# A change to a kernel

A Trainium2 kernel in Tile. Each change is traced through the code before it is run; then its result is given, and at the end why.

## The inputs

From the reference program:

~~~python
D_MODEL = 1024
BATCH = 1
SEQ = 512
DEPTH = 1
HEAD_DIM = 64
BLOCK = 128
EPS = 1e-6
NEG_INF = -1e30
SWA_Q_HEADS = 8
SWA_KV_HEADS = 2
SWA_WINDOW = 128
DIL_PATTERNS = ((128, 1), (512, 4), (2048, 16))
N_DIL = 3
DIL_HEADS = 4
SSM_GROUP = 16
SSM_GROUPS = 32
SSM_WIDTH = SSM_GROUP * SSM_GROUPS
SSM_STATE = 64
DT_MIN = 1e-3
DT_MAX = 1e-1
N_BRANCH = 3
FFN_DIM = 2816
CONV_WIDTH = 3
A_Q = SWA_Q_HEADS * HEAD_DIM
A_KV = SWA_KV_HEADS * HEAD_DIM
B_Q = N_DIL * DIL_HEADS * HEAD_DIM
B_KV = DIL_HEADS * HEAD_DIM
GATE_W = N_BRANCH * D_MODEL
IN_SPLITS = (A_Q, A_KV, A_KV, B_Q, B_KV, B_KV, SSM_WIDTH, GATE_W)
IN_WIDTH = A_Q + 2 * A_KV + B_Q + 2 * B_KV + SSM_WIDTH + GATE_W
kernel_name = "hybrid_swa_dilated_s5_gated_block"
~~~

The reference program's inputs, by name, type and shape:

~~~text
x: float32 [1, 512, 1024]
norm_mix: float32 [1, 1024]
w_in: float32 [1, 1024, 5632]
attn_sinks: float32 [1, 8]
ssm_lambda_re: float32 [1, 32, 64]
ssm_lambda_im: float32 [1, 32, 64]
ssm_log_dt: float32 [1, 32]
ssm_b_re: float32 [1, 32, 64, 16]
ssm_b_im: float32 [1, 32, 64, 16]
ssm_c_re: float32 [1, 32, 16, 64]
ssm_c_im: float32 [1, 32, 16, 64]
ssm_d: float32 [1, 512]
w_glu: float32 [1, 512, 512]
b_glu: float32 [1, 512]
w_branch_a: float32 [1, 512, 1024]
w_branch_b: float32 [1, 256, 1024]
w_branch_c: float32 [1, 512, 1024]
w_out: float32 [1, 1024, 1024]
norm_ffn: float32 [1, 1024]
w_up: float32 [1, 1024, 5632]
conv_w: float32 [1, 3, 5632]
conv_b: float32 [1, 5632]
w_down: float32 [1, 2816, 1024]
norm_final: float32 [1024]
~~~

## The kernel

This version passes the check below. Parts that the changes do not touch are left out, as marked.

~~~python
import math
from contextlib import ExitStack
import concourse.bass as bass
import concourse.tile as tile
from concourse import mybir
from concourse._compat import with_exitstack
from concourse.masks import make_identity
F32 = mybir.dt.float32
F32R = mybir.dt.float32r
I32 = mybir.dt.int32
AF = mybir.ActivationFunctionType
ALU = mybir.AluOpType
AX = mybir.AxisListType
NWARM = 32
AUX_FIRST = (20, 33, 35)
T = 512
DM = 1024
KD = DM // 128
NT = T // 128
FF = 2816
NF = FF // 128
EPS = 1e-6
NEG = -1e30
SCALE = 0.125
C_QA, C_KA, C_VA, C_QD, C_KD, C_VD, C_U, C_G = 0, 512, 640, 768, 1536, 1792, 2048, 2560
# ... lines 26 to 32 left out
):
    nc = tc.nc
    V, S, G, PE, SY = nc.vector, nc.scalar, nc.gpsimd, nc.tensor, nc.sync
    ctx.enter_context(tc.manual_schedule())
    const = ctx.enter_context(tc.tile_pool(name="const", bufs=1))
    st = ctx.enter_context(tc.tile_pool(name="st", bufs=4))
    hp_ = ctx.enter_context(tc.tile_pool(name="hT", bufs=1))
    yp = ctx.enter_context(tc.tile_pool(name="y8k", bufs=3))
    sl = ctx.enter_context(tc.tile_pool(name="sl", bufs=46))
    dr = ctx.enter_context(tc.tile_pool(name="dr", bufs=2, space=bass.MemoryType.DRAM))
    psp = ctx.enter_context(tc.tile_pool(name="psp", bufs=2, space=bass.MemoryType.PSUM))
    PSB = {"mm": 2, "sc": 2, "pt": 2, "o": 2}
    def slot(shape, dt=F32, name="s"):
        return sl.tile(shape, dt, tag="s", name=name)
    def y8(shape, dt=F32, name="y"):
        return yp.tile(shape, dt, tag="y8", name=name)
    def bank(tag, shape=(128, 512), name=None):
        return psp.tile(list(shape), F32, tag=tag, bufs=PSB[tag], name=name or tag)
    def cst(shape, name, dt=F32):
        return const.tile(shape, dt, name=name)
    def copy_act(o, i, scale=None):
        if scale is None:
            S.activation(o, i, AF.Copy)
        else:
            S.activation(o, i, AF.Copy, scale=scale)
    class Chunk:
        def __init__(self, loads, pieces):
            self.loads, self.defs, self.p = loads, pieces, {}
            self.own = pieces[0][2] is not None
        def load(self):
            self.raw = st.tile([128, 2048], F32, tag="raw", bufs=2, name="raw")
            for dst, src in self.loads:
                SY.dma_start(dst(self.raw), src)
        def split(self, i, hi_eng=None, lo_eng=None):
            shape, pairs, mk = self.defs[i]
            hi, lo = (mk or piece)(shape, "whi"), (mk or piece)(shape, "wlo")
            for view, src in pairs:
                r = src(self.raw)
                if hi_eng is None:
                    copy_act(view(hi), r)
                else:
                    hi_eng.tensor_copy(view(hi), r)
                (lo_eng or V).tensor_tensor(view(lo), r, view(hi).bitcast(F32), op=ALU.subtract)
            self.p[i] = (hi, lo)
    def piece(shape, tag):
        return st.tile(shape, F32R, tag=tag, name=tag)
    def full(t):
        return t
    def cols(w, c0, nl=1):
        def v(r):
            return r[:, :].rearrange("p (k n) -> p k n", n=256)
        wv = w.rearrange("(k p) n -> p k n", p=128)
        n = KD // nl
        c = Chunk([(lambda r, i=i: v(r)[:, i * n:i * n + n, :], wv[:, i * n:i * n + n, c0:c0 + 256])
                   for i in range(nl)],
                  [([128, 4, 256], [(lambda t: t[:, :, :], lambda r, i=i: v(r)[:, 4 * i:4 * i + 4, :])], None)
                   for i in range(2)])
        c.get = lambda k, a: tuple(t[:, k % 4, a * 128:a * 128 + 128] for t in c.p[k // 4])
        return c
    def qcols(w, cc):
        def v(r):
            return r[:, :].rearrange("p (k g n) -> p k g n", g=2, n=128)
        def src(r, i, j):
            return v(r)[:, 4 * i:4 * i + 4].rearrange("p k g (j d) -> p k j g d", j=2)[:, :, j, :, :]
        loads = []
        for g in range(2):
            c0 = C_QA + g * 256 + cc * 128
            loads.append((lambda r, g=g: v(r)[:, :, g, :],
                          w.rearrange("(k p) n -> p k n", p=128)[:, :, c0:c0 + 128]))
        c = Chunk(loads, [([128, 4, 2, 2, 64],
# ... lines 103 to 106 left out
    def rows(nk, n, loads):
        pc = 1024 // nk
        def v(r):
            return r[:, :].rearrange("p (k n) -> p k n", n=n)
        c = Chunk([(lambda r, d=d: d(v(r)), s) for d, s in loads],
                  [([128, nk, pc], [(lambda t: t[:, :, :], lambda r, i=i: v(r)[:, :, i * pc:(i + 1) * pc])], None)
                   for i in range(n // pc)])
        def get(k, a):
            o = a * 128 % pc
            return tuple(t[:, k, o:o + 128] for t in c.p[a * 128 // pc])
        c.get = get
        return c
    def krows(w, k0, nk, c0, mk=None):
        def v(r):
            return r[:, 0:nk * 512].rearrange("p (k n) -> p k n", n=512)
        c = Chunk([(v, w.rearrange("(k p) n -> p k n", p=128)[:, k0:k0 + nk, c0:c0 + 512])],
                  [([128, 2, 512], [(lambda t: t[:, :, :], lambda r, i=i: v(r)[:, 2 * i:2 * i + 2, :])], None)
                   for i in range(nk // 2)] if mk is None else
                  [([128, 1, 512], [(lambda t: t[:, :, :], lambda r, i=i: v(r)[:, i:i + 1, :])], mk)
                   for i in range(nk)])
        n = 2 if mk is None else 1
        c.get = lambda k: tuple(t[:, k % n, :] for t in c.p[k // n])
        return c
    def mm3(ps, w, xh, xl, first, last):
        wh, wl = w
        PE.matmul(ps, wh, xh, start=first, stop=False)
        PE.matmul(ps, wh, xl, start=False, stop=False)
        PE.matmul(ps, wl, xh, start=False, stop=last)
    def mm3m(ps, xh, xl, w, first, last):
        wh, wl = w
        PE.matmul(ps, xh, wh, start=first, stop=False)
        PE.matmul(ps, xh, wl, start=False, stop=False)
        PE.matmul(ps, xl, wh, start=False, stop=last)
    def tile_mm(ps, w, c, nk, act, o=slice(0, T)):
        for k in range(nk):
            xh, xl = act(k)
            mm3(ps[:, o], w.get(k, c), xh[:, o], xl[:, o], k == 0, k == nk - 1)
# ... lines 144 to 147 left out
    def add(chunk, fn):
        units.append((chunk, fn))
        return len(units) - 1
    def before(u, *fns):
        plan.setdefault(u, []).extend(fns)
    def run(first, live):
        order, start, last = [], [], {}
        for u, (c, _) in enumerate(units):
            if id(c) not in last:
                order.append(c)
                start.append(u)
            last[id(c)] = u
        state = {"loaded": 1, "live": live}
        done = [0] * len(order)
        done[0] = len(first.defs)
        def load_to(n):
            while state["loaded"] < min(n, len(order)):
                order[state["loaded"]].load()
                state["loaded"] += 1
# ... lines 167 to 204 left out
    def emit(fn):
        if deferring[0]:
            queue.append(fn)
        else:
            fn()
    def pump(n):
        for _ in range(min(n, len(queue))):
            queue.pop(0)()
    def ts(o, i, s1, op0, s2=None, op1=None):
        if op1 is None:
            emit(lambda: V.tensor_scalar(o, i, s1, None, op0=op0))
        else:
            emit(lambda: V.tensor_scalar(o, i, s1, s2, op0=op0, op1=op1))
        return o
    def stt(o, a, s, b, op0, op1):
        emit(lambda: V.scalar_tensor_tensor(o, a, s, b, op0=op0, op1=op1))
        return o
    def tt(o, a, b, op, eng=None):
        emit(lambda: (eng or V).tensor_tensor(o, a, b, op=op))
        return o
    mhalf, epsv = cst([128, 1], "mhalf"), cst([128, 1], "epsv")
    V.memset(mhalf, -0.5)
    V.memset(epsv, EPS)
    warm = cst([128, 1], "warm")
    S.activation(warm, mhalf, AF.Tanh)
# ... lines 230 to 232 left out
    def load_x(t):
        SY.dma_start(xa[t // 2][:, t % 2, :], x[0, t * 128:(t + 1) * 128, :])
# ... lines 235 to 261 left out
    sink = cst([128, 8], "sink")
    SY.dma_start(sink, attn_sinks.to_broadcast([128, 8]))
    hT = [hp_.tile([128, KD, T], F32R, tag=n, name=n) for n in ("hTh", "hTl")]
    stat = cst([128, 32], "stat")
    def rstd_of(dst, ss):
        V.tensor_scalar(dst, ss, 1.0 / DM, EPS, op0=ALU.mult, op1=ALU.add)
        G.tensor_tensor(dst, dst, mhalf.to_broadcast(list(dst.shape)), op=ALU.pow)
    def to_hT(pair, xs, gcol, dst, tags, hook=lambda: None):
        for kk in range(KD // 2):
# ... lines 271 to 276 left out
            for k in (2 * kk, 2 * kk + 1):
                S.activation(dst[0][:, k, o], pb[:, k % 2, :], AF.Copy, scale=gcol[:, k:k + 1])
            for k in (2 * kk, 2 * kk + 1):
                V.scalar_tensor_tensor(dst[1][:, k, o], pb[:, k % 2, :], gcol[:, k:k + 1],
# ... lines 281 to 285 left out
    def square1(t):
        junk = st.tile([128, DM], F32, tag="whi", name="junk")
        S.activation(junk, xa[t // 2][:, t % 2, :], AF.Square, accum_out=stat[:, t:t + 1])
    def rstd1(t):
        rstd_of(stat[:, 4 + t:5 + t], stat[:, t:t + 1])
    def scale1(t):
        xv, rs = xa[t // 2][:, t % 2, :], stat[:, 4 + t:5 + t]
        if t % 2 == 0:
            V.tensor_scalar(xv, xv, rs, None, op0=ALU.mult)
        else:
            copy_act(xv[:, 512:], xv[:, 512:], scale=rs)
            V.tensor_scalar(xv[:, :512], xv[:, :512], rs, None, op0=ALU.mult)
    def trans1(pair, hook=lambda: None):
        to_hT(pair, [lambda k, i=i: xa[pair][:, i, k * 128:(k + 1) * 128] for i in range(2)], vcol[:, 0:8], hT,
              ("pt", "sc", "pt", "sc"), hook)
    def h_act(k):
        return hT[0][:, k, :], hT[1][:, k, :]
# ... lines 303 to 305 left out
    def u_first(c):
        for a in range(2):
            ups[c, a] = bank("mm" if c == 0 else "o")
        half = KD // 2
        for kind, ks in ((0, range(KD)), (2, range(half)), (1, range(KD)), (2, range(half, KD))):
            for a in range(2):
                for k in ks:
                    w, xa_ = cu[c].get(k, a)[kind // 2], h_act(k)[kind % 2]
                    PE.matmul(ups[c, a][:, P0_], w, xa_[:, P0_], start=kind == 0 and k == 0,
                              stop=kind == 2 and k == KD - 1)
    def u_second(c):
        if c == 0:
            uT[0] = y8([128, 4, T], name="uT")
        for a in range(2):
            tile_mm(ups[c, a], cu[c], a, KD, h_act, P1_)
            copy_act(uT[0][:, 2 * c + a, :], ups[c, a])
# ... lines 322 to 327 left out
    def masks_pool():
        G.memset(maskA, 0.0)
        G.memset(maskB, 0.0)
        for m_, strict in ((maskA, 1), (maskB, 0)):
            G.affine_select(out=m_[:, 128:256], in_=m_[:, 128:256], pattern=[[-1, 128]], base=0,
                            channel_multiplier=1, compare_op=ALU.is_ge, fill=NEG)
            G.affine_select(out=m_[:, 0:128], in_=m_[:, 0:128], pattern=[[1, 128]], base=-strict,
                            channel_multiplier=-1, compare_op=ALU.is_ge, fill=NEG)
    def masks_dve():
        V.tensor_reduce(mod4, ident[:, :].rearrange("p (a b) -> p b a", b=4), axis=AX.X, op=ALU.add)
        V.tensor_scalar(mod4, mod4, -1.0, -NEG, op0=ALU.add, op1=ALU.mult)
        V.tensor_tensor(mask2[:, :].rearrange("p (a b) -> p a b", b=4),
                        maskB[:, 128:256].rearrange("p (a b) -> p a b", b=4),
                        mod4[:, None, :].to_broadcast([128, 32, 4]), op=ALU.min)
        V.tensor_scalar(nsink, sink, -1.0, None, op0=ALU.mult)
        V.tensor_reduce(i32, ident[:, :].rearrange("p (b c) -> p c b", c=32), axis=AX.X, op=ALU.add)
    cnt = [0]
    def tiny(n=16, dt=F32):
        cnt[0] += 1
        return cst([128, n], f"t{cnt[0]}", dt)[:, :]
    MUL, ADD, SUB = ALU.mult, ALU.add, ALU.subtract
    MAGIC = 12582912.0
    ex = [tiny() for _ in range(4)]
    exi = tiny(dt=I32)
    def exact_exp(o, i):
        c, k, r, p = ex
        ts(c, i, -87.0, ALU.max, 88.0, ALU.min)
        ts(k, c, 1.0 / math.log(2.0), MUL, MAGIC, ADD)
        ts(k, k, MAGIC, SUB)
        stt(r, k, -0.693359375, c, MUL, ADD)
        stt(r, k, 2.12194440e-4, r, MUL, ADD)
        ts(p, r, 1.0 / 5040.0, MUL)
        for f in (720.0, 120.0, 24.0, 6.0, 2.0, 1.0):
            stt(p, p, 1.0 / f, r, ADD, MUL)
        ts(exi, k, 127.0, ADD, 8388608.0, MUL)
        return stt(o, p, 1.0, exi.bitcast(F32), ADD, MUL)
    def exact_sincos(sn, cs, th):
        k, r, r2, s = ex
        ts(k, th, 2.0 / math.pi, MUL, MAGIC, ADD)
        ts(k, k, MAGIC, SUB)
        stt(r, k, -1.5703125, th, MUL, ADD)
        stt(r, k, -4.837512969970703125e-4, r, MUL, ADD)
        stt(r, k, -7.549789948768648e-8, r, MUL, ADD)
        tt(r2, r, r, MUL)
        ts(s, r2, -1.9515295891e-4, MUL)
        stt(s, s, 8.3321608736e-3, r2, ADD, MUL)
        stt(s, s, -1.6666654611e-1, r2, ADD, MUL)
        stt(s, s, 1.0, r, ADD, MUL)
        c = ts(tiny(), r2, 2.443315711809948e-5, MUL)
        stt(c, c, -1.388731625493765e-3, r2, ADD, MUL)
        stt(c, c, 4.166664568298827e-2, r2, ADD, MUL)
        stt(c, c, -0.5, r2, ADD, MUL)
        ts(c, c, 1.0, ADD)
        f = ts(tiny(), k, 0.25, MUL, -0.375, ADD)
        ts(f, f, MAGIC, ADD)
        ts(f, f, MAGIC, SUB)
        q = stt(tiny(), f, -4.0, k, MUL, ADD)
        e1, e2, e3 = (ts(tiny(), q, float(v), ALU.is_equal) for v in (1, 2, 3))
        odd = tt(tiny(), e1, e3, ADD)
        even = ts(tiny(), odd, -1.0, MUL, 1.0, ADD)
        sg = tt(tiny(), e2, e3, ADD)
        ts(sg, sg, -2.0, MUL, 1.0, ADD)
        cg = tt(tiny(), e1, e2, ADD)
        ts(cg, cg, -2.0, MUL, 1.0, ADD)
        a, b = tt(tiny(), s, even, MUL), tt(tiny(), c, odd, MUL)
        tt(a, a, b, ADD)
        tt(sn, a, sg, MUL)
        a, b = tt(tiny(), c, even, MUL), tt(tiny(), s, odd, MUL)
        tt(a, a, b, ADD)
        tt(cs, a, cg, MUL)
    def cmul(o, a, b, t, eng=None):
        tt(t[0], a[0], b[0], MUL, eng)
        tt(t[1], a[1], b[1], MUL, eng)
        tt(t[2], a[0], b[1], MUL, eng)
        tt(t[3], a[1], b[0], MUL, eng)
        tt(o[0], t[0], t[1], SUB, eng)
        tt(o[1], t[2], t[3], ADD, eng)
    pcol = cst([128, 48], "pcol")
    lr, li, ld, dcol = pcol[:, 0:16], pcol[:, 16:32], pcol[:, 32:48], vcol2[:, 32:48]
    dt_, mag, sn, cs, ar, ai, fr, fi, mag4 = (tiny() for _ in range(9))
    W, Vw, V0, V0b, DI, eb, ea = [], [], [], [], [], [], []
    def bc(v):
        return v[:, :, None].to_broadcast([128, 16, 16])
    def ssm_cols():
        pp = bank("o")
        PE.transpose(pp[:, 0:48], prow, ident[0:48, 0:48])
        V.tensor_copy(pcol, pp[:, 0:48])
    def ssm_cols2():
        pp = bank("sc")
        PE.transpose(pp[:, 0:48], vrow2, ident[0:48, 0:48])
        V.tensor_copy(vcol2, pp[:, 0:48])
        V.tensor_scalar(bglu_h, vcol2[:, 8:12], 0.5, None, op0=ALU.mult)
    def ssm_scalars():
        deferring[0] = True
        exact_exp(dt_, ld)
        exact_exp(mag, tt(tiny(), lr, dt_, MUL))
        exact_sincos(sn, cs, tt(tiny(), li, dt_, MUL))
        tt(ar, mag, cs, MUL)
        tt(ai, mag, sn, MUL)
        nr = ts(tiny(), ar, -1.0, ADD)
        den = tt(tiny(), lr, lr, MUL)
        tmp = tt(tiny(), li, li, MUL)
        tt(den, den, tmp, ADD)
        emit(lambda: V.reciprocal(den, den))
        tt(fr, nr, lr, MUL)
        tt(fi, ai, lr, MUL)
        tt(tmp, ai, li, MUL)
        tt(fr, fr, tmp, ADD)
        tt(fr, fr, den, MUL)
        tmp2 = tt(tiny(), nr, li, MUL)
        tt(fi, fi, tmp2, SUB)
        tt(fi, fi, den, MUL)
        tt(mag4, mag, mag, MUL)
        tt(mag4, mag4, mag4, MUL)
        deferring[0] = False
    def ssm_phase():
        ct = [tiny() for _ in range(4)]
        def csq(a):
            o = (tiny(), tiny())
            cmul(o, a, a, ct, G)
            return o
        pw = [csq(csq((cs, sn)))]
        for _ in range(6):
            pw.append(csq(pw[-1]))
        te, ta = slot([128, 2, 16, 16], name="eb"), slot([128, 2, 16, 8], name="ea")
        tc_ = slot([128, 4, 16, 8], name="esc")
        eb.extend(te[:, i] for i in range(2))
        ea.extend(ta[:, i] for i in range(2))
        for tab, lv, p0 in ((eb, 4, 0), (ea, 3, 4)):
            G.memset(tab[0][:, :, 0:1], 1.0)
            G.memset(tab[1][:, :, 0:1], 0.0)
            for l in range(lv):
                n = 1 << l
                p = [v[:, :, None].to_broadcast([128, 16, n]) for v in pw[p0 + l]]
                cmul([tab[i][:, :, n:2 * n] for i in range(2)], [tab[i][:, :, 0:n] for i in range(2)], p,
                     [tc_[:, i, :, 0:n] for i in range(4)], G)
    wt = []
    def ssm_b():
        deferring[0] = True
        W.append(y8([128, 2, 4, 16, 16], name="W"))
        wt.extend(slot([128, 2, 16, 16], name="wt") for _ in range(2))
        cmul([W[0][:, i, 3] for i in range(2)], [b[:, :, :] for b in braw], [bc(fr), bc(fi)],
             [t[:, i] for t in wt for i in range(2)])
        for tau in (2, 1, 0):
            cmul([W[0][:, i, tau] for i in range(2)], [W[0][:, i, tau + 1] for i in range(2)], [bc(ar), bc(ai)],
                 [t[:, i] for t in wt for i in range(2)])
        deferring[0] = False
    def ssm_c():
        v0 = slot([128, 2, 16, 16], name="V0")
        for i in range(2):
            pb = bank("pt")
            for a in range(4):
                PE.transpose(pb[:, a * 128:(a + 1) * 128], craw[i][:, a].rearrange("r d p -> r (d p)"), ident)
            pbv = pb[:, :].rearrange("p (q g h) -> p q g h", g=2, h=16)
            for g in range(2):
                copy_act(v0[64 * g:64 * g + 64, i], pbv[64 * g:64 * g + 64, :, g, :])
        V0.extend(v0[:, i] for i in range(2))
        DI.append(slot([128, 16, 32], name="DI"))
        tt(DI[0], i32[:, None, :].to_broadcast([128, 16, 32]), dcol[:, :, None].to_broadcast([128, 16, 32]), MUL)
        for i in range(2):
            for g in range(2):
                p = slice(64 * g, 64 * g + 64)
                copy_act(V0b[i][p, :, g, :], V0[i][p], scale=None if i == 0 else -1.0)
    def ssm_cpow():
        Vw.append(y8([128, 2, 4, 16, 16], name="Vw"))
        vt = [slot([128, 2, 16, 16], name="vt") for _ in range(2)]
        prev = V0
        for k in range(4):
            nxt = [Vw[0][:, i, k] for i in range(2)]
            cmul(nxt, prev, [bc(ar), bc(ai)], [t[:, i] for t in vt for i in range(2)], G)
            prev = nxt
            if k in (2, 3):
                yield
    INJ, OB, TZ, US, BDs = {}, {}, {}, {}, []
    def expand(dst, src, j, scale=None):
        for g in range(2):
            p = slice(64 * g, 64 * g + 64)
            copy_act(dst[p, :, :, g, :], src[p].rearrange("p k (t j) h -> p t k j h", j=4)[:, :, :, j, :], scale=scale)
    def ssm_bd(j):
        for i in range(2):
            expand(BDs[j % 2][i], W[0][:, i], j)
        US[j] = slot([128, 4, 128], name="us")
        for tau in range(4):
            V.tensor_copy(US[j][32 * tau:32 * tau + 32],
                          uT[0][32 * j:32 * j + 32].rearrange("p t (c a) -> p t c a", a=4)[:, :, :, tau])
    def ssm_inj(j):
        bd = BDs[j % 2]
        INJ[j] = [slot([128, 4, 128], name="inj") for _ in range(2)]
        for i in range(2):
            pb = bank("pt")
            for t in range(4):
                PE.transpose(pb[:, t * 128:(t + 1) * 128],
                             bd[i][:, t].rearrange("p k g h -> p (k g h)"), ident)
            copy_act(INJ[j][i][:, :, :], pb[:, :].rearrange("p (t c) -> p t c", t=4))
        pk = bank("o", (128, 4, 32))
        for t in range(4):
            for i in range(2):
                PE.matmul(pk[:, t, :], bd[i][:, t].rearrange("p k g h -> p (k g h)"),
                          V0b[i][:, 4 * t + j].rearrange("p g h -> p (g h)"), start=(i == 0), stop=(i == 1))
        tz = TZ[j]
        for ti in range(4):
            for to in range(ti + 1, 4):
                b = 3 - (to - ti)
                copy_act(tz[32 * ti:32 * ti + 32, :, to, :], pk[32 * b:32 * b + 32, :, :])
        for ti in range(4):
            tt(tz[32 * ti:32 * ti + 32, :, ti, :], pk[96:128, :, :],
               DI[0][96:128].rearrange("p (t j) c -> p t j c", j=4)[:, :, j, :], ADD)
    def ssm_ob(j):
        for i in range(2):
            expand(OB[j][i], Vw[0][:, i], j, None if i == 0 else -1.0)
    yS = []
    Es, Xs, A4s = {}, {}, {}
    def ssm_e(j):
        def v(tab):
            return tab.rearrange("p (t j) b -> p t j b", j=4)[:, :, j, :]
        b = [v(t)[:, :, None, :].to_broadcast([128, 4, 8, 16]) for t in eb]
        a = [v(t)[:, :, :, None].to_broadcast([128, 4, 8, 16]) for t in ea]
        E = [slot([128, 4, 8, 16], name="E") for _ in range(2)]
        t0 = slot([128, 4, 8, 16], name="et")
        tt(E[0], b[0], a[0], MUL, G)
        tt(t0, b[1], a[1], MUL, G)
        tt(E[0], E[0], t0, SUB, G)
        tt(E[1], b[0], a[1], MUL, G)
        tt(t0, b[1], a[0], MUL, G)
        tt(E[1], E[1], t0, ADD, G)
        Es[j] = [e[:, :, :, :].rearrange("p t a b -> p (t a b)") for e in E]
        A4s[j] = slot([128, 4, 128], name="a4")
        V.tensor_copy(A4s[j], mag4.rearrange("p (t j) -> p t j", j=4)[:, :, j:j + 1].to_broadcast([128, 4, 128]))
        V.memset(A4s[j][:, :, 0:1], 0.0)
    def ssm_m1(j):
        Er, Ei = Es.pop(j)
        s = []
        inj = INJ.pop(j)
        for i in range(2):
            pb = bank("sc", (128, 4, 128))
            for t in range(4):
                PE.matmul(pb[:, t, :], inj[i][:, t, :], US[j][:, t, :], start=True, stop=True)
            s.append(pb[:, :, :].rearrange("p t c -> p (t c)"))
        a, b, zr, zi = (slot([128, 512], name="z")[:, :] for _ in range(4))
        tt(zr, s[0], Er, MUL)
        tt(a, s[1], Ei, MUL)
        tt(zi, s[1], Er, MUL)
        tt(b, s[0], Ei, MUL)
        tt(zr, zr, a, ADD, G)
        tt(zi, zi, b, SUB, G)
        a4 = A4s.pop(j)[:, :, :].rearrange("p t c -> p (t c)")
        V.tensor_tensor_scan(a, a4, zr, 0.0, op0=MUL, op1=ADD)
        V.tensor_tensor_scan(b, a4, zi, 0.0, op0=MUL, op1=ADD)
        X = [slot([128, 4, 128], name="X") for _ in range(2)]
        x3 = slot([128, 512], name="xt")[:, :]
        def sh(v):
            return v.rearrange("p (t c) -> p t c", c=128)[:, :, 0:127]
        for i in range(2):
            G.memset(X[i][:, :, 0:1], 0.0)
        tt(zr, a, Er, MUL)
        tt(x3, b, Ei, MUL)
        tt(X[0][:, :, 1:128], sh(zr), sh(x3), SUB, G)
        tt(zi, a, Ei, MUL)
        tt(b, b, Er, MUL)
        tt(X[1][:, :, 1:128], sh(zi), sh(b), ADD, G)
        Xs[j] = X
    def ssm_m2(j):
        if not yS:
            yS.append(y8([128, 4, T], name="yS"))
        X, tz, us, ob = Xs.pop(j), TZ.pop(j), US.pop(j), OB.pop(j)
        py = bank("o", (128, 4, 128))
        for t in range(4):
            PE.matmul(py[:, t, :], tz[:, t].rearrange("p a b -> p (a b)"), us[:, t, :], start=True, stop=False)
            for i in range(2):
                PE.matmul(py[:, t, :], ob[i][:, t].rearrange("p k g h -> p (k g h)"), X[i][:, t, :],
                          start=False, stop=(i == 1))
        for tau in range(4):
            o = yS[0][32 * j:32 * j + 32].rearrange("p t (c a) -> p t c a", a=4)[:, :, :, tau]
            if tau % 2:
                V.tensor_copy(o, py[32 * tau:32 * tau + 32])
            else:
                copy_act(o, py[32 * tau:32 * tau + 32])
    def to_nat(src, name, strided=False):
        pb = bank("pt")
        v = src[:, :].rearrange("p (i r) -> p r i", r=4) if strided else src[:, :].rearrange("p (b i) -> p b i", b=4)
        for b in range(4):
            PE.transpose(pb[:, b * 128:(b + 1) * 128], v[:, b, :], ident)
        o = slot([128, 4, 128], name=name)
        copy_act(o, pb[:, :].rearrange("p (b c) -> p b c", b=4))
        return o
    proj = {}
    def proj_unit(chunk, a, key):
        def fn():
            ps = bank("mm")
            tile_mm(ps, chunk, a, KD, h_act)
            proj[key] = slot([128, T], name="pj")
            copy_act(proj[key], ps)
        return add(chunk, fn)
    ya = []
    VA = []
    def attn_a(i):
        nk = 1 if i == 0 else 2
        k0 = 0 if i == 0 else (i - 1) * 128
        mx, nm, l, es = (cst([128, 8], f"{n}{i}") for n in ("mxA", "nmA", "lA", "esA"))
        kA = proj["kA"]
        P = {}
        for jp in range(2):
            pb = [bank("sc", (128, 2, 256)) for _ in range(2)]
            for a in range(2):
                for g in range(2):
                    p = slice(64 * g, 64 * g + 64)
                    PE.matmul(pb[g][:, a, 0:nk * 128], proj["qA", 2 * jp + a][p, i * 128:i * 128 + 128],
                              kA[p, k0:k0 + nk * 128], start=True, stop=True)
            for g in range(2):
                sm = slot([128, 2, 256], name="smA")
                for a in range(2):
                    h = g * 4 + 2 * jp + a
                    P[h] = sm[:, a, 0:nk * 128]
                    V.tensor_tensor_reduce(out=P[h], in0=pb[g][:, a, 0:nk * 128],
                                           in1=maskA[:, 256 - nk * 128:256], scale=1.0, scalar=-3e38,
                                           op0=ADD, op1=ALU.max, accum_out=mx[:, h:h + 1])
            if jp == 0:
# ... lines 645 to 648 left out
        for h in range(8):
            S.activation(P[h], P[h], AF.Exp, bias=nm[:, h:h + 1], scale=SCALE, accum_out=l[:, h:h + 1])
        tt(l, l, es, ADD)
        V.reciprocal(l, l)
# ... lines 653 to 658 left out
        for kb in range(nk):
            pTs = []
            for g in range(2):
# ... lines 662 to 665 left out
                copy_act(pT, pb)
                pTs.append(pT)
            yield
            for g in range(2):
                PE.matmul(po[64 * g:64 * g + 64, :], VA[0][:, k0 // 128 + kb, 64 * g:64 * g + 64], pTs[g],
                          start=(kb == 0), stop=(kb == nk - 1), skip_group_check=True)
        pov = po[:, :].rearrange("p (j q) -> p j q", j=4)
        o = slice(i * 128, i * 128 + 128)
        copy_act(ya[0][:, :, o], pov)
        tt(ya[1][:, :, o], pov, ya[0][:, :, o].bitcast(F32), SUB)
        yield
    zh, zl, yc = {}, {}, []
    GC = math.sqrt(2.0 / math.pi)
    def gelu(t):
        y = yS[0][:, t, :]
        a = slot([128, T], name="ge")
        S.activation(a, y, AF.Square, scale=math.sqrt(0.044715))
        stt(a, a, 1.0, y, ADD, MUL)
        yield
        S.activation(a, a, AF.Tanh, scale=GC)
        stt(y, a, 1.0, y, ADD, MUL)
        yield
        zh[t], zl[t] = slot([128, T], F32R, name="zh"), slot([128, T], F32R, name="zl")
        copy_act(zh[t], y)
        tt(zl[t], y, zh[t][:, :].bitcast(F32), SUB)
        yield
    def glu_unit(chunk, t):
        def fn():
            if not yc:
                yc.extend(y8([128, 4, T], F32R, name=f"yc{i}") for i in range(2))
            ps = bank("mm")
            tile_mm(ps, chunk, t, 4, lambda k: (zh[k], zl[k]))
            a = slot([128, T], name="gl")
            S.activation(a, ps, AF.Tanh, bias=bglu_h[:, t:t + 1], scale=0.25)
            stt(a, a, 1.0, yS[0][:, t, :], ADD, MUL)
            copy_act(yc[0][:, t, :], a, scale=0.25)
            stt(yc[1][:, t, :], a, 0.25, yc[0][:, t, :].bitcast(F32), MUL, SUB)
        return add(chunk, fn)
    yb = {}
    VB = {}
    def r4(v):
        return v.rearrange("p (i r) -> p r i", r=4)
    def attn_b(hp):
        mx, nm, l = (cst([128, 3, 4, 2], f"{n}{hp}") for n in ("mxB", "nmB", "lB"))
        kB = proj["kB", hp]
        P0 = {}
        for ip in range(2):
            pb = [bank("sc", (128, 2, 256)) for _ in range(2)]
            for a in range(2):
                i = 2 * ip + a
                nk, k0 = (1, 0) if i == 0 else (2, (i - 1) * 128)
                for e in range(2):
                    p = slice(64 * e, 64 * e + 64)
                    PE.matmul(pb[e][:, a, 0:nk * 128], proj["qB", 0, hp][p, i * 128:i * 128 + 128],
                              kB[p, k0:k0 + nk * 128], start=True, stop=True)
            for e in range(2):
                sm = slot([128, 2, 256], name="smB0")
                for a in range(2):
# ... lines 724 to 726 left out
                    V.tensor_tensor_reduce(out=P0[i, e], in0=pb[e][:, a, 0:nk * 128],
                                           in1=maskB[:, 256 - nk * 128:256], scale=1.0, scalar=-3e38,
                                           op0=ADD, op1=ALU.max, accum_out=mx[:, 0, i, e:e + 1])
            if ip == 0:
# ... lines 731 to 733 left out
        for i in range(4):
            for e in range(2):
                v = P0[i, e]
                S.activation(v, v, AF.Exp, bias=nm[:, 0, i, e:e + 1], scale=SCALE, accum_out=l[:, 0, i, e:e + 1])
        nl = cst([128, 4, 2, 2], f"nlB{hp}")
        V.tensor_copy(nl[:, :, 0, :], nm[:, 0])
        V.tensor_copy(nl[:, :, 1, :], l[:, 0])
        d1 = dr.tile([T, 4], F32, tag="d1", name="d1")
        nlp = cst([128, 4, 2, 2], f"nlpB{hp}")
        SQ = G
# ... lines 744 to 749 left out
        for g in (1, 2):
            mk = maskB[:, 128:256] if g == 1 else mask2[:, :]
            pb = [bank("sc", (128, 4, 128)) for _ in range(2)]
            for r in range(4):
                for e in range(2):
                    p = slice(64 * e, 64 * e + 64)
                    PE.matmul(pb[e][:, r, :], r4(proj["qB", g, hp][p, :])[:, r, :], r4(kB[p, :])[:, r, :],
                              start=True, stop=True)
            for e in range(2):
                sm = slot([128, 4, 128], name="smB1")
                for r in range(4):
                    V.tensor_tensor_reduce(out=sm[:, r, :], in0=pb[e][:, r, :], in1=mk, scale=1.0, scalar=-3e38,
                                           op0=ADD, op1=ALU.max, accum_out=mx[:, g, r, e:e + 1])
                P12[g, e] = sm
            ts(nmf[:, g, :], mxf[:, g, :], -SCALE, MUL)
            for e in range(2):
                for r in range(4):
                    v = P12[g, e][:, r, :]
                    S.activation(v, v, AF.Exp, bias=nm[:, g, r, e:e + 1], scale=SCALE,
                                 accum_out=l[:, g, r, e:e + 1])
            yield
# ... lines 771 to 777 left out
        ew = cst([128, 3, 8], f"ewB{hp}")
        tt(ew, mn[:, None, :].to_broadcast([128, 3, 8]), nf, SUB)
        S.activation(ew, ew, AF.Exp)
        tt(lf, lf, ew, MUL)
        tt(mn, lf[:, 0, :], lf[:, 1, :], ADD)
        tt(mn, mn, lf[:, 2, :], ADD)
        V.reciprocal(mn, mn)
        tt(ew, ew, mn[:, None, :].to_broadcast([128, 3, 8]), MUL)
        d2 = dr.tile([T, 2], F32, tag="d2", name="d2")
        SQ.dma_start(d2[:, :].rearrange("(i r) e -> i (r e)", r=4), ew[:, 0, :])
# ... lines 788 to 801 left out
        for e in range(2):
# ... lines 803 to 806 left out
            copy_act(pT, pb)
            pTs.append(pT)
        for i in range(4):
            for e in range(2):
# ... lines 811 to 814 left out
        for r in range(4):
            for e in range(2):
                PE.matmul(r4(po[64 * e:64 * e + 64, :])[:, r, :], VB[hp][1][:, r, 64 * e:64 * e + 64],
                          pTs[e][:, r * 128:(r + 1) * 128], start=(r == 0), stop=False, skip_group_check=True)
        for kb in range(2):
            pTs = []
            first = 1 if kb == 0 else 0
            for e in range(2):
# ... lines 823 to 827 left out
                copy_act(pT[:, first * 128:], pb[:, first * 128:])
                pTs.append(pT)
            yield
            for i in range(first, 4):
                for e in range(2):
                    vb = i - 1 if kb == 0 else i
                    PE.matmul(po[64 * e:64 * e + 64, i * 128:(i + 1) * 128],
                              VB[hp][0][:, vb, 64 * e:64 * e + 64], pTs[e][:, i * 128:(i + 1) * 128],
                              start=False, stop=(kb == 1 and i == 3), skip_group_check=True)
        yb[hp] = [slot([128, T], F32R, name="yb") for _ in range(2)]
        copy_act(yb[hp][0], po)
        tt(yb[hp][1], po, yb[hp][0][:, :].bitcast(F32), SUB)
        yield
    m, th = {}, {}
    def gate_unit(chunk, a, b, d):
        def fn():
            ps = bank("mm")
            tile_mm(ps, chunk, a, KD, h_act)
            t = slot([128, T], name="th")
            S.activation(t, ps, AF.Tanh, scale=0.5)
            if b == 0:
                m[d] = t
            else:
                th[b, d] = t
        return add(chunk, fn)
    def gate_chunks(b):
        return [cols(w_in[0], C_G + b * DM + c * 256) for c in range(4)]
# ... lines 855 to 871 left out
    def mix(d):
        mh[d], ml[d] = slot([128, T], F32R, name="mh"), slot([128, T], F32R, name="ml")
        copy_act(mh[d], m[d], scale=0.5)
        stt(ml[d], m[d], 0.5, mh[d][:, :].bitcast(F32), MUL, SUB)
    def branch_units(nk, loads, act, b):
        n = 2048 // nk
        us_ = []
        for c in range(DM // n):
            ch = rows(nk, n, loads(c * n, n))
            for a in range(n // 128):
                us_.append(branch_unit(ch, a, nk, act, b, c * (n // 128) + a))
        return us_
    x1 = []
# ... lines 885 to 888 left out
    def h2_act(k):
        return h2[0][:, k, :], h2[1][:, k, :]
    def residual(t, half, ps, sq):
        o = slice(half * 512, half * 512 + 512)
        v = x1[t // 2][:, t % 2, o]
        tt(v, v, ps, ADD)
        S.activation(ps, v, AF.Square, accum_out=sq[:, half * 4 + t:half * 4 + t + 1])
    def rms(t, sq):
        r = sq[:, 8 + t:9 + t]
        tt(r, sq[:, t:t + 1], sq[:, 4 + t:5 + t], ADD)
        rstd_of(r, r)
        return r
# ... lines 901 to 926 left out
    def norm2(pair, tags):
        if not h2:
            h2.extend(hp_.tile([128, KD, T], F32R, tag=n, name=n + "2") for n in ("hTh", "hTl"))
        to_hT(pair, [lambda k, x_=xs[2 * pair + i]: x_[k // 4][:, k % 4 * 128:k % 4 * 128 + 128] for i in range(2)],
              vcol2[:, 0:8], h2, tags)
    cpar = cst([128, 4, NF * 2], "cpar")
    cws = []
    def conv_load():
        for i in range(2):
            cws.append(slot([88, 128], name="cw"))
            for a in range(2):
                k = 2 * i + a
                src = conv_w[0, k] if k < 3 else conv_b[0]
                SY.dma_start(cws[i][44 * a:44 * a + 44, :], src.rearrange("(k p) -> k p", p=128))
    def conv_params():
        for i in range(2):
            pb = bank("pt")
            PE.transpose(pb[:, 0:88], cws[i], ident[0:88, 0:88])
            V.tensor_copy(cpar[:, 2 * i:2 * i + 2, :].rearrange("p a k -> p (a k)"), pb[:, 0:88])
    def conv(dst, ps, f):
        S.activation(dst, ps, AF.Identity, bias=cpar[:, 3, f:f + 1], scale=cpar[:, 2, f:f + 1])
        stt(dst[:, 1:T], ps[:, 0:T - 1], cpar[:, 1, f:f + 1], dst[:, 1:T], MUL, ADD)
        stt(dst[:, 2:T], ps[:, 0:T - 2], cpar[:, 0, f:f + 1], dst[:, 2:T], MUL, ADD)
    gh, gl, cc = {}, {}, []
    fps = {}
    def up_use(c, a, val):
        ps = fps.pop((c, a, val))
        if not cc:
            cc.append(y8([128, 4, T], name="cc"))
        f = 2 * c + a
        g, v = cc[0][:, a, :], cc[0][:, 2 + a, :]
        if not val:
            conv(g, ps, f)
            later.append(lambda: S.activation(g, g, AF.Silu))
            return
        conv(v, ps, NF + f)
        def product():
            tt(v, v, g, MUL)
            gh[f], gl[f] = slot([128, T], F32R, name="gh"), slot([128, T], F32R, name="gl")
            copy_act(gh[f], v)
            later.append(lambda: tt(gl[f], v, gh[f][:, :].bitcast(F32), SUB))
        later.append(product)
    def up_unit(chunk, c, a, val, o, tag):
        def fn():
            if o.start == 0:
                fps[c, a, val] = bank(tag, name="up")
            tile_mm(fps[c, a, val], chunk, a, KD, h2_act, o)
            if o.stop == T:
                up_use(c, a, val)
        return fn
    gfin = []
    def load_gfin():
        gfin.append(hp_.tile([128, DM], F32, tag="hTh", name="gfin"))
        SY.dma_start(gfin[0], norm_final[None, :].to_broadcast([128, DM]))
    DTAG = (("sc", "sc", "pt", "pt"), ("mm", "mm", "o", "o"))
    def down_unit(chunk, half, k0, n):
        def fn():
# ... lines 984 to 997 left out
            for t, k, c in order:
# ... lines 999 to 1006 left out
                mm3m(ps, gh[kk][:, o], gl[kk][:, o], w, starts, stops)
                if not stops:
                    continue
                if kk < NF - 1:
                    y = x1[t // 2][:, t % 2, 512:1024]
                    tt(y, y, ps, ADD)
                    continue
                if half == 0:
                    residual(t, half, acc[t], fss)
                    row = x1[t // 2][:, t % 2, whole]
                    stt(fss[:, 8 + t:9 + t], fss[:, t:t + 1], 1.0 / DM, epsv, MUL, ADD)
                    tt(row, row, gfin[0][:, whole], MUL, G)
                    continue
                y, oc = x1[t // 2][:, t % 2, 512 + c.start:512 + c.stop], cc[0][:, t, c]
                ss = fss[:, 4 + t:5 + t] if c.start == 0 else fss[:, 12:13]
                tt(y, y, ps, ADD)
                S.activation(ps, y, AF.Square, accum_out=ss)
                for f in rest[:1] if final and t == NT - 1 else rest[:]:
                    rest.remove(f)
                    f()
                tt(oc, y, gfin[0][:, 512 + c.start:512 + c.stop], MUL, G if t < NT - 2 else V)
                parts.append(ss)
                if c.stop == 512:
                    for ss in parts:
                        ms = fss[:, 8 + t:9 + t]
                        stt(ms, ss, 1.0 / DM, ms, MUL, ADD)
                    parts.clear()
                    finish(t)
        return fn
    parts, rest = [], []
    def finish(t):
        ms, row, y = fss[:, 8 + t:9 + t], x1[t // 2][:, t % 2, 0:512], cc[0][:, t, :]
        G.tensor_tensor(ms, ms, mhalf, op=ALU.pow)
        def first():
            copy_act(row, row, scale=ms)
            SY.dma_start(out[0, t * 128:(t + 1) * 128, 0:512], row)
        def second():
            ts(y, y, ms, MUL)
            SY.dma_start(out[0, t * 128:(t + 1) * 128, 512:1024], y)
        rest.extend((first, second))
        if t == NT - 1:
            first()
            second()
        elif t < NT - 2:
            rest.pop(0)()
    wup = bank("o", name="wup")
    for i in range(NWARM):
        PE.transpose(wup[:, 0:128], ident, ident)
    masks_pool()
    for i in range(2):
        V0b.append(slot([128, 16, 2, 16], name="V0b"))
        G.memset(V0b[i], 0.0)
    for j in range(2):
        BDs.append([slot([128, 4, 4, 2, 16], name="bd") for _ in range(2)])
        for i in range(2):
            G.memset(BDs[j][i], 0.0)
    pv = bank("o")
    PE.transpose(pv[:, 0:8], vrow, ident[0:8, 0:8])
    square1(0)
    rstd1(0)
    scale1(0)
    square1(1)
    rstd1(1)
    cu[0].split(0, V, G)
    scale1(1)
    V.tensor_copy(vcol, pv[:, 0:8])
    cu[0].split(1, V, G)
    ssm_scalars()
    trans1(0)
    V.tensor_copy(prow[32:48, :].rearrange("q (g p) -> q g p", g=2), lrow[32:48, :, None].to_broadcast([16, 2, 64]))
    for t in (2, 3):
        square1(t)
        rstd1(t)
        scale1(t)
    u_first(0)
    V.tensor_copy(vrow2[32:48, :].rearrange("q (b c) -> q b c", b=4), drow[32:48, None, :].to_broadcast([16, 4, 32]))
    cu[1].split(0, V, G)
    cu[1].split(1, V, G)
    ssm_cols()
    trans1(1, lambda: pump(2))
    for j in range(4):
        OB[j] = [slot([128, 4, 4, 2, 16], name="ob") for _ in range(2)]
        TZ[j] = slot([128, 4, 4, 32], name="tz")
        for t in (*OB[j], TZ[j]):
            G.memset(t, 0.0)
    masks_dve()
    u_first(1)
    ssm_cols2()
    ssm_c()
    pump(36)
    u_second(0)
    add(cu[1], lambda: u_second(1))
    for c in range(2):
        ch = qcols(w_in[0], c)
        for a in range(2):
            proj_unit(ch, a, ("qA", 2 * c + a))
    ch = cols(w_in[0], C_KA)
    proj_unit(ch, 0, "kA")
    proj_unit(ch, 1, "vA")
    for c, ch in enumerate(gate_chunks(0)):
        for a in range(2):
            gate_unit(ch, a, 0, 2 * c + a)
    for c0, key in ((C_KD, lambda a: ("kB", a)), (C_QD, lambda a: ("qB", 0, a)), (C_VD, lambda a: ("vB", a)),
                    (C_QD + 256, lambda a: ("qB", 1, a)), (C_QD + 512, lambda a: ("qB", 2, a))):
        ch = cols(w_in[0], c0)
        for a in range(2):
            proj_unit(ch, a, key(a))
    def loads_a(c0, n):
        v = w_branch_a[0].rearrange("(g j d) n -> g d j n", g=2, j=4)
        return [(lambda r, g=g: r[64 * g:64 * g + 64, :, :], v[g][:, :, c0:c0 + n]) for g in range(2)]
    branch_units(4, loads_a, lambda k: (ya[0][:, k, :], ya[1][:, k, :]), 0)
    for c, ch in enumerate(gate_chunks(1)):
        for a in range(2):
            gate_unit(ch, a, 1, 2 * c + a)
    gc = gate_chunks(2)
    for c, ch in enumerate(gc[:2]):
        for a in range(2):
            gate_unit(ch, a, 2, 2 * c + a)
    ch = rows(4, 512, [(lambda r: r, w_glu[0].rearrange("(k p) n -> p k n", p=128))])
    for t in range(4):
        glu_unit(ch, t)
    wb = w_branch_b[0].rearrange("(k p) n -> p k n", p=128)
    branch_units(2, lambda c0, n: [(lambda r: r, wb[:, :, c0:c0 + n])], lambda k: (yb[k][0], yb[k][1]), 1)
    for c, ch in enumerate(gc[2:]):
        for a in range(2):
            gate_unit(ch, a, 2, 4 + 2 * c + a)
    wc = w_branch_c[0].rearrange("(k p) n -> p k n", p=128)
    branch_units(4, lambda c0, n: [(lambda r: r, wc[:, :, c0:c0 + n])],
                 lambda k: (yc[0][:, k, :], yc[1][:, k, :]), 2)
    u_out = len(units)
    mk = lambda shape, tag: slot(shape, F32R, name="wo")
    ko = [krows(w_out[0], 4 * (i % 2), 4, 512 * (i // 2), mk if i < 2 else None) for i in range(4)]
    for pair, half, last in ((0, 0, False), (0, 1, True), (1, 1, False), (1, 0, True)):
        for ci in range(2):
            add(ko[2 * half + ci], out_unit(ko[2 * half + ci], pair, half, ci, last))
    for u, i, n in ((63, 0, 1), (64, 0, 2), (65, 0, 3), (66, 0, 4), (66, 1, 1), (67, 1, 2), (68, 1, 3), (69, 1, 4),
                    (69, 2, 1), (70, 2, 2), (71, 3, 1), (72, 3, 2)):
        early.setdefault(u, []).append((ko[i], n))
    u_up = len(units)
    for c in range(NF // 2):
        cg, cv = cols(w_up[0], c * 256), cols(w_up[0], FF + c * 256)
        for o in ((P0_, P1_) if c == 0 else (slice(0, T),)):
            for val, ch in enumerate((cg, cv)):
                for a in range(2):
                    add(ch, up_unit(ch, c, a, val, o, ("mm", "o")[val]))
    u_down = len(units)
    for half in range(2):
        k0 = 0
        for n in (2, 4, 4, 4, 4, 4):
            ch = krows(w_down[0], k0, n, half * 512)
            add(ch, down_unit(ch, half, k0, n))
            k0 += n
    def st_(g):
        return lambda: next(g)
    CP = ssm_cpow()
    A = [attn_a(i) for i in range(4)]
    B = [attn_b(i) for i in range(2)]
    before(0, lambda: pump(99), ssm_b, lambda: pump(6), ssm_phase)
    before(1, lambda: pump(9))
    before(2, lambda: pump(9))
    before(3, lambda: ssm_bd(0))
    before(4, lambda: ssm_inj(0), lambda: ssm_bd(1), lambda: ssm_e(0), st_(CP))
    before(5, lambda: ssm_inj(1), lambda: ssm_bd(2))
    before(6, lambda: ssm_inj(2), lambda: ssm_bd(3), lambda: ssm_m1(0), st_(CP), lambda: ssm_e(1))
    before(7, lambda: ssm_inj(3), st_(A[0]))
    before(8, lambda: VA.append(to_nat(proj["vA"], "VA")), lambda: ssm_ob(0), st_(A[0]))
    before(9, lambda: ssm_m2(0), lambda: ssm_ob(1), lambda: ssm_m1(1), lambda: ssm_e(2))
    before(10, lambda: ssm_ob(2), st_(A[0]), st_(A[1]))
    before(11, lambda: ssm_ob(3), st_(A[0]), st_(A[1]))
    before(12, lambda: ssm_m2(1), lambda: ssm_m1(2), lambda: ssm_e(3))
    before(13, st_(A[1]), st_(A[2]))
    before(14, st_(A[1]), st_(A[2]))
    before(15, st_(A[1]), lambda: ssm_m2(2), lambda: ssm_m1(3))
    before(16, st_(A[2]), st_(A[3]))
    before(17, st_(A[2]), st_(A[3]))
    before(18, st_(A[2]), lambda: ssm_m2(3))
    before(19, st_(A[3]))
    before(20, st_(A[3]), lambda: VB.setdefault(0, [to_nat(proj["vB", 0], "VB0")]))
    before(21, st_(A[3]), lambda: VB[0].append(to_nat(proj["vB", 0], "VB1", True)))
    before(22, lambda: VB.setdefault(1, [to_nat(proj["vB", 1], "VB0")]))
    before(23, lambda: VB[1].append(to_nat(proj["vB", 1], "VB1", True)))
    for u, h in ((25, 0), (26, 0), (28, 0), (30, 0), (31, 1), (32, 1), (33, 0), (34, 1), (35, 0), (36, 0), (36, 1),
                 (37, 0), (38, 0), (39, 1), (41, 1), (42, 1), (43, 1), (44, 1)):
        before(u, st_(B[h]))
    for t in range(4):
        g = gelu(t)
        for i in range(3):
            before(37 + t + i, st_(g))
    before(27, conv_load)
    before(30, conv_params)
    before(u_out + 2, lambda: S.activation(warm, mhalf, AF.Silu))
    before(u_out + 5, lambda: norm2(0, ("pt", "o", "pt", "o")))
    before(u_up + 2, lambda: norm2(1, ("pt", "sc", "pt", "sc")))
    before(u_down + 1, load_gfin)
    run(cu[1], 2)
_INS = ['x', 'norm_mix', 'w_in', 'attn_sinks', 'ssm_lambda_re', 'ssm_lambda_im', 'ssm_log_dt', 'ssm_b_re',
        'ssm_b_im', 'ssm_c_re', 'ssm_c_im', 'ssm_d', 'w_glu', 'b_glu', 'w_branch_a', 'w_branch_b', 'w_branch_c',
        'w_out', 'norm_ffn', 'w_up', 'conv_w', 'conv_b', 'w_down', 'norm_final']
_OUTS = [((1, 512, 1024), 'float32')]
def kernel(**inputs):
    import numpy as _np
    import concourse.bacc as _bacc
    import concourse.tile as _tile
    from concourse import mybir as _mybir
    from concourse.bass_utils import run_bass_kernel_spmd as _run
    nc = _bacc.Bacc("TRN2", target_bir_lowering=False, num_devices=1)
    arrays, args = {}, []
    for name in _INS:
        a = _np.ascontiguousarray(inputs[name])
        arrays[f"in_{name}_dram"] = a
        args.append(nc.dram_tensor(f"in_{name}_dram", a.shape, _mybir.dt.from_np(a.dtype), kind="ExternalInput").ap())
    for i, (shape, dtype) in enumerate(_OUTS):
        dt = _mybir.dt.from_np(_np.dtype(dtype))
        args.append(nc.dram_tensor(f"out_{i}_dram", shape, dt, kind="ExternalOutput").ap())
    with _tile.TileContext(nc) as tc:
        hybrid_block(tc, *args)
    r = _run(nc, [arrays], core_ids=[0])
    return r.results[0]["out_0_dram"]
~~~

## The check

Each version is built for the chip and then run in the instruction-level simulator with its race detector on. The run must end, and the outputs must be finite and agree with the reference within bounds. A version can fail by a data race, a semaphore race, a deadlock, NaN or inf, wrong values, a read of memory that it has not written, or a refusal by the build. The simulator fills memory that was never written with NaN and refuses most reads of bytes that still belong to an earlier tile. Tile gives a tile its slot at its first write; tiles of one tag take their slots in the order in which the code first writes them, while other ready work may be reordered; a deadlock over slots is found when the kernel is built.

## Change 1, to the kernel above

~~~diff
--- before.py
+++ after.py
@@ -404,7 +404,9 @@
         tt(o[1], t[2], t[3], ADD, eng)
     pcol = cst([128, 48], "pcol")
     lr, li, ld, dcol = pcol[:, 0:16], pcol[:, 16:32], pcol[:, 32:48], vcol2[:, 32:48]
-    dt_, mag, sn, cs, ar, ai, fr, fi, mag4 = (tiny() for _ in range(9))
+    dt_, mag, ar, ai, fr, fi, mag4 = (tiny() for _ in range(7))
+    cssn = tiny(32)
+    cs, sn = cssn[:, 0:16], cssn[:, 16:32]
     W, Vw, V0, V0b, DI, eb, ea = [], [], [], [], [], [], []
     def bc(v):
         return v[:, :, None].to_broadcast([128, 16, 16])
@@ -441,14 +443,18 @@
         tt(mag4, mag4, mag4, MUL)
         deferring[0] = False
     def ssm_phase():
-        ct = [tiny() for _ in range(4)]
+        ct, sq = tiny(), tiny(32)
         def csq(a):
-            o = (tiny(), tiny())
-            cmul(o, a, a, ct, G)
+            o = tiny(32)
+            tt(sq, a, a, MUL, G)
+            tt(ct, a[:, 0:16], a[:, 16:32], MUL, G)
+            tt(o[:, 0:16], sq[:, 0:16], sq[:, 16:32], SUB, G)
+            tt(o[:, 16:32], ct, ct, ADD, G)
             return o
-        pw = [csq(csq((cs, sn)))]
+        pk = [csq(csq(cssn))]
         for _ in range(6):
-            pw.append(csq(pw[-1]))
+            pk.append(csq(pk[-1]))
+        pw = [(v[:, 0:16], v[:, 16:32]) for v in pk]
         te, ta = slot([128, 2, 16, 16], name="eb"), slot([128, 2, 16, 8], name="ea")
         tc_ = slot([128, 4, 16, 8], name="esc")
         eb.extend(te[:, i] for i in range(2))
@@ -1049,6 +1055,13 @@
             second()
         elif t < NT - 2:
             rest.pop(0)()
+    for j in range(4):
+        OB[j] = [slot([128, 4, 4, 2, 16], name="ob") for _ in range(2)]
+        TZ[j] = slot([128, 4, 4, 32], name="tz")
+        for t in OB[j]:
+            V.memset(t, 0.0)
+        S.activation(TZ[j][:, :, :, :].rearrange("p a b c -> p (a b c)"), epsv.to_broadcast([128, 512]), AF.Copy,
+                     scale=0.0)
     wup = bank("o", name="wup")
     for i in range(NWARM):
         PE.transpose(wup[:, 0:128], ident, ident)
@@ -1084,11 +1097,6 @@
     cu[1].split(1, V, G)
     ssm_cols()
     trans1(1, lambda: pump(2))
-    for j in range(4):
-        OB[j] = [slot([128, 4, 4, 2, 16], name="ob") for _ in range(2)]
-        TZ[j] = slot([128, 4, 4, 32], name="tz")
-        for t in (*OB[j], TZ[j]):
-            G.memset(t, 0.0)
     masks_dve()
     u_first(1)
     ssm_cols2()
@@ -1167,22 +1175,22 @@
     before(3, lambda: ssm_bd(0))
     before(4, lambda: ssm_inj(0), lambda: ssm_bd(1), lambda: ssm_e(0), st_(CP))
     before(5, lambda: ssm_inj(1), lambda: ssm_bd(2))
-    before(6, lambda: ssm_inj(2), lambda: ssm_bd(3), lambda: ssm_m1(0), st_(CP), lambda: ssm_e(1))
+    before(6, lambda: ssm_inj(2), lambda: ssm_bd(3), st_(CP))
     before(7, lambda: ssm_inj(3), st_(A[0]))
-    before(8, lambda: VA.append(to_nat(proj["vA"], "VA")), lambda: ssm_ob(0), st_(A[0]))
-    before(9, lambda: ssm_m2(0), lambda: ssm_ob(1), lambda: ssm_m1(1), lambda: ssm_e(2))
-    before(10, lambda: ssm_ob(2), st_(A[0]), st_(A[1]))
-    before(11, lambda: ssm_ob(3), st_(A[0]), st_(A[1]))
-    before(12, lambda: ssm_m2(1), lambda: ssm_m1(2), lambda: ssm_e(3))
-    before(13, st_(A[1]), st_(A[2]))
-    before(14, st_(A[1]), st_(A[2]))
-    before(15, st_(A[1]), lambda: ssm_m2(2), lambda: ssm_m1(3))
+    before(8, lambda: VA.append(to_nat(proj["vA"], "VA")), st_(A[0]))
+    before(9, lambda: ssm_m1(0), lambda: ssm_e(1))
+    before(10, st_(A[0]), st_(A[1]), lambda: ssm_ob(0))
+    before(11, st_(A[0]), st_(A[1]), lambda: ssm_ob(1))
+    before(12, lambda: ssm_m2(0), lambda: ssm_m1(1), lambda: ssm_e(2))
+    before(13, st_(A[1]), st_(A[2]), lambda: ssm_ob(2))
+    before(14, st_(A[1]), st_(A[2]), lambda: ssm_ob(3))
+    before(15, st_(A[1]), lambda: ssm_m2(1), lambda: ssm_m1(2), lambda: ssm_e(3))
     before(16, st_(A[2]), st_(A[3]))
     before(17, st_(A[2]), st_(A[3]))
-    before(18, st_(A[2]), lambda: ssm_m2(3))
+    before(18, st_(A[2]), lambda: ssm_m2(2), lambda: ssm_m1(3))
     before(19, st_(A[3]))
     before(20, st_(A[3]), lambda: VB.setdefault(0, [to_nat(proj["vB", 0], "VB0")]))
-    before(21, st_(A[3]), lambda: VB[0].append(to_nat(proj["vB", 0], "VB1", True)))
+    before(21, st_(A[3]), lambda: VB[0].append(to_nat(proj["vB", 0], "VB1", True)), lambda: ssm_m2(3))
     before(22, lambda: VB.setdefault(1, [to_nat(proj["vB", 1], "VB0")]))
     before(23, lambda: VB[1].append(to_nat(proj["vB", 1], "VB1", True)))
     for u, h in ((25, 0), (26, 0), (28, 0), (30, 0), (31, 1), (32, 1), (33, 0), (34, 1), (35, 0), (36, 0), (36, 1),
~~~

### Trace

1. Hunks in order.
- Scalars: `cs` and `sn` become halves of one [128,32] const tile `cssn`.
- `ssm_phase`: `csq` works on packed [128,32] tiles on GpSimd; `pw` is rebuilt as pairs of slices.
- The OB/TZ block (12 tiles of tag "s", 2 KiB each) moves ahead of `wup`. OB is zeroed by `V.memset`, and TZ by a ScalarE Copy of `epsv` with scale 0.
- The old block with `G.memset` goes away.
- The plan: `ssm_m1`, `ssm_e`, `ssm_ob` and `ssm_m2` move to later units. This touches tags "s", "y8", "sc" and "o", and the tiles `Vw`, `yS`, INJ, US, E, X.

2. Packed square. `exact_sincos(sn, cs, ...)` writes columns 16:32 and 0:16 of `cssn`, so both halves are written before `ssm_phase`: `ssm_scalars` queues those writes and `before(0, lambda: pump(99), ssm_b, ...` drains the queue first. In `csq`, `sq` holds c² and s²; `o[:, 0:16]` is c²−s², and `o[:, 16:32]` is `ct + ct`, which is 2cs. The old code formed c·s + s·c, the same value. `sq` and `ct` are reused by each call, and Tile orders those accesses. `pw` yields 7 pairs; `pw[p0 + l]` reaches index 6. The operands are SBUF fp32, legal for GpSimd. The values close.

3. Zero fills. `epsv` is written by `V.memset(epsv, EPS)` long before the new block. A Copy of 1e-6 × 0.0 gives 0.0, on 512 elements per partition, into TZ viewed as [128,512], which is contiguous. `OB` and `TZ` exist as dicts by then. Every byte of both is written before `expand` or the `tz` copies touch part of it. That closes.

4. Tag "s" order. The 12 tiles come before V0b (2) and BD (4) where they once followed them. All 18 are live together in both versions before `ssm_c`. The total for later units cannot be formed in full, since attn lines are left out; E, A4, US and INJ live longer for some j.

5. Operand order in the plan. `ssm_m1(0)` at 9 reads `Es[0]` from 4, and INJ and US from earlier units. `ssm_e(1)` at 9 precedes `ssm_m1(1)` at 12; `ssm_e(2)` at 12 precedes 15; `ssm_e(3)` at 15 precedes 18. `ssm_m2(0)` at 12 follows `ssm_ob(0)` at 10; `ssm_m2(1)` at 15 follows `ssm_ob(1)` at 11; 18 and 21 follow 13 and 14. `ssm_ob` needs all four taus of `Vw`, and the second `st_(CP)` at 6 completes k=3. `gelu` starts at 37, after `ssm_m2(3)` at 21. No dict key is missing.

6. Tag "y8" holds `bufs=3` tiles of 8 KiB. Known users: `uT` at `u_second(0)`, `W` in `ssm_b` at unit 0, `Vw` at the first CP step (unit 4), and `yS` in `ssm_m2(0)`. Question: does the later `ssm_ob(3)` keep `Vw` too long?
Last reads: `uT` and `W` in `ssm_bd(3)` at unit 6 in both versions; `Vw` in `ssm_ob(3)`, at 11 before and at 14 after.

7. The other candidate is `ya`, whose allocation is in left-out lines of attn_a. Its printed use `ya[0][:, :, o]` with `pov` of [128,4,128] makes two tiles of [128,4,512], 8 KiB each. Where can they live? The pools come to: hT 2 × 16 = 32 KiB, y8 24 KiB, sl 46 × 2 = 92 KiB, st 2 × 8 raw + 4 × 4 whi + 4 × 4 wlo = 48 KiB. Sum 196 KiB. The Trainium skill's SBUF page gives about 208 KiB usable, so 12 KiB remain for const and nothing there can take 16 KiB more. A slot of tag "s" cannot hold 8 KiB without growing all 46. The tag "y8" is the place that fits: `ya` twice plus `yS` make exactly three, and `yc` takes over after the branch A units.

8. When is `ya` first written? A[0] has nk=1. It gets exactly four `next` calls (7, 8, 10, 11) in both versions, and its `ya` columns must be written within them. The last segment, before the final `yield`, holds `copy_act(ya[0][:, :, o], pov)` and the `tt` into `ya[1]`. The printed kb loop gives one yield before it and the closing one after, so the call at 11 runs those writes. A[1] has nk=2 and five calls (10, 11, 13, 14, 15), consistent.

9. Old order on "y8": yS at 9 takes a slot freed by `uT` or `W`. At 11, `ssm_ob(3)` is emitted first, releasing `Vw`, then `st_(A[0])` writes `ya[0]` and `ya[1]` into the two remaining slots. Three live at most.

10. New order: at 11, `st_(A[0])` writes `ya[0]` and `ya[1]`; these take the slots of `uT` and `W`, while `Vw` holds the third. At 12, `ssm_m2(0)` runs `yS.append(y8(...))`, and its first write, tau = 0, is `copy_act(o, py[0:32])` on ScalarE. All three slots are taken by `Vw`, `ya[0]`, `ya[1]`. `ya` is read by `branch_units` at 25 to 32, far later. `Vw` is read by `ssm_ob(2)` at 13 and `ssm_ob(3)` at 14, through `expand`, whose `copy_act` is ScalarE too.

11. Could ScalarE run `ssm_ob(3)` before the yS copy? The kernel enters `tc.manual_schedule()`, and the skill's PSUM page states the ScalarE queue is strict FIFO. The yS copy waits for the release of `Vw`; that release waits for copies behind it in the same queue. It is a cycle.

12. Weighing. Packed algebra and zero fills close. The slot cycle on "y8" follows on every schedule in emission order; one unprinted link is the pool of `ya`, fixed by the byte sum. The forecast is a deadlock over slots, found at build.

Verdict before the run: it deadlocks (chance of passing: 9 in 100).

### Result

The version deadlocked.

~~~text
DeadlockException: Deadlock detected!
Tile yS_1574 (needed by I-1588, InstActivation from kernel.py::55) is waiting for a slot of tag 'y8' of pool 'y8k' (bufs=3); all of that tag's slots are held by Vw_995, ya0_1432, ya1_1433.
Tile raw_1734 (needed by I-1735, InstDMACopy from kernel.py::65) is waiting for a slot of tag 'raw' (without tag= or offset=, a tile's tag is its name) of pool 'st' (bufs=2); all of that tag's slots are held by raw_1430, raw_1572.
Tile sc_1687 (needed by I-1689, InstMatmult from kernel.py::640) is waiting for a slot of tag 'sc' (without tag= or offset=, a tile's tag is its name) of pool 'psp' (bufs=2); all of that tag's slots are held by sc_1592, sc_1597.
If the tiles on a line above must be live at the same time, raise bufs= for their tag or give some of them another tag.
  line 1229, in kernel: with _tile.TileContext(nc) as tc:
~~~

## Trying a fix

Step 10 found it: yS_1574 lacks a "y8" slot because Vw_995, ya0_1432 and ya1_1433 hold all three. The plan lines for 13 and 14 are at fault; the last reads of Vw must precede ssm_m2(0). The raw and sc lines are likely its backlog.

~~~diff
--- before.py
+++ after.py
@@ -1182,7 +1182,7 @@
     before(10, st_(A[0]), st_(A[1]), lambda: ssm_ob(0))
     before(11, st_(A[0]), st_(A[1]), lambda: ssm_ob(1))
-    before(12, lambda: ssm_m2(0), lambda: ssm_m1(1), lambda: ssm_e(2))
-    before(13, st_(A[1]), st_(A[2]), lambda: ssm_ob(2))
-    before(14, st_(A[1]), st_(A[2]), lambda: ssm_ob(3))
+    before(12, lambda: ssm_ob(2), lambda: ssm_ob(3), lambda: ssm_m2(0), lambda: ssm_m1(1), lambda: ssm_e(2))
+    before(13, st_(A[1]), st_(A[2]))
+    before(14, st_(A[1]), st_(A[2]))
     before(15, st_(A[1]), lambda: ssm_m2(1), lambda: ssm_m1(2), lambda: ssm_e(3))
     before(16, st_(A[2]), st_(A[3]))
~~~

All reads of Vw now stand ahead of the first yS copy, so its slot comes free without anything behind that copy. OB is already allocated, so the move adds no slot of tag "s". The delayed E, INJ, US and X tiles bring that tag to about 44 of 46 near unit 12, with left-out attention tiles uncertain. That hidden count is the main risk; passing is likely. Chance of passing: 85 in 100.

The patched version passed the check.

The run confirms that the cycle over "y8" is gone and that no second fault stood behind it; the patched version was not run on a chip. The patch cures the fault for the check. It gives up the spread of `ssm_ob(2)` and `ssm_ob(3)` over units 13 and 14: their eight ScalarE copies now stand ahead of `ssm_m2(0)`. By the printed plan, units 10 and 11 would clear this cycle too. The count of 44 leans on left-out attention lines and is not proven.

## Why change 1 failed

The check's text says that Tile gives a tile its slot at its first write. That write waits for the last use of a tile that must give up its slot, so the last use must not wait for the write in turn. Here it did, because both stand in the in-order queue of ScalarE and the last reads of `Vw` came behind the write.

Before the change, `before(11, lambda: ssm_ob(3), st_(A[0]), st_(A[1]))` put the last read of `Vw` ahead of the writes of `ya`, with `ssm_ob(2)` at 10 and `yS` already placed at 9.

On a chip. The build stops while the instructions are being ordered, so no program exists and nothing reaches a chip.

The trace in hindsight. Steps 10 and 11 decided it and hold. Recounted: 32 + 24 + 92 + 48 = 196 KiB; highest `pw` index 4 + 2 = 6; units 25 to 32 for branch A; four calls of `A[0]`. Step 7 rested on a left-out line, the allocation of `ya`, and reached it by byte sum; the message confirms it by naming both `ya` tiles as holders of `y8`. Step 8 rested on partly left-out yields of `attn_a`; the message confirms that `ya` held its slots when `yS` asked. The patched version keeps the packed square, the zero fills and the later `ssm_m1`, `ssm_e` and `ssm_m2`.

To carry over. When calls are moved between units of a hand-ordered plan, recount for each small tag which tiles hold slots at every first write, and check that the last use of any tile to be released does not wait for that write, either behind it in the same in-order queue or through other instructions that wait for it.
